# A change to a kernel

A Trainium2 kernel in Tile. Each change is traced through the code before it is run; then its result is given, and at the end why.

## The inputs

From the reference program:

~~~python
D_MODEL = 2048
BATCH = 1
SEQ = 256
DEPTH = 1
MEM_LEN = 256
RMS_EPS = 1e-6
MLSTM_HEADS = 4
MLSTM_WIDTH = D_MODEL // 2
MLSTM_V_DIM = MLSTM_WIDTH // MLSTM_HEADS
MLSTM_QK_DIM = MLSTM_V_DIM // 2
MLSTM_QK_WIDTH = MLSTM_HEADS * MLSTM_QK_DIM
MLSTM_CHUNK = 64
GATE_SOFTCAP = 15.0
RWKV_WIDTH = D_MODEL // 2
RWKV_HEAD = 64
RWKV_HEADS = RWKV_WIDTH // RWKV_HEAD
RWKV_DECAY_RANK = 64
RWKV_A_RANK = 64
RWKV_GATE_RANK = 160
RWKV_GN_EPS = 64e-5
MLSTM_COLS = (MLSTM_QK_WIDTH, MLSTM_QK_WIDTH, MLSTM_WIDTH, MLSTM_WIDTH, MLSTM_HEADS, MLSTM_HEADS)
RWKV_COLS = (RWKV_WIDTH, RWKV_WIDTH, RWKV_WIDTH, RWKV_DECAY_RANK, RWKV_A_RANK, RWKV_GATE_RANK)
MLSTM_TOTAL = sum(MLSTM_COLS)
RWKV_TOTAL = sum(RWKV_COLS)
GATE_TOTAL = 2 * D_MODEL
IN_COLS = MLSTM_TOTAL + RWKV_TOTAL + GATE_TOTAL
XATTN_HEADS = 4
XATTN_HEAD_DIM = 128
XATTN_WIDTH = XATTN_HEADS * XATTN_HEAD_DIM
D_FF = 4 * D_MODEL
CONV_WIDTH = 3
kernel_name = "hybrid_mlstm_rwkv7_gated_xattn_convffn"
~~~

The reference program's inputs, by name, type and shape:

~~~text
x: float32 [1, 256, 2048]
mem: float32 [1, 256, 2048]
mix_pre_norm: float32 [1, 2048]
w_in: float32 [1, 2048, 10536]
mlstm_b_i: float32 [1, 4]
mlstm_b_f: float32 [1, 4]
mlstm_head_norm: float32 [1, 1024]
rwkv_mu: float32 [1, 3360]
rwkv_w0: float32 [1, 1024]
rwkv_w_up: float32 [1, 64, 1024]
rwkv_a0: float32 [1, 1024]
rwkv_a_up: float32 [1, 64, 1024]
rwkv_g_up: float32 [1, 160, 1024]
rwkv_k_k: float32 [1, 1024]
rwkv_k_a: float32 [1, 1024]
rwkv_r_k: float32 [1, 16, 64]
rwkv_ln_g: float32 [1, 1024]
rwkv_ln_b: float32 [1, 1024]
w_branch_a: float32 [1, 1024, 2048]
w_branch_b: float32 [1, 1024, 2048]
w_mix_out: float32 [1, 2048, 2048]
mix_post_norm: float32 [1, 2048]
xattn_pre_norm: float32 [1, 2048]
mem_norm: float32 [1, 2048]
xattn_wq: float32 [1, 2048, 512]
xattn_wkv: float32 [1, 2048, 1024]
xattn_wo: float32 [1, 512, 2048]
xattn_post_norm: float32 [1, 2048]
ffn_pre_norm: float32 [1, 2048]
ffn_w_up: float32 [1, 2048, 16384]
ffn_conv_w: float32 [1, 3, 16384]
ffn_conv_b: float32 [1, 16384]
ffn_w_down: float32 [1, 8192, 2048]
ffn_post_norm: float32 [1, 2048]
~~~

## The kernel

This version passes the check below. Parts that the changes do not touch are left out, as marked.

~~~python
import math
from contextlib import ExitStack
import numpy as np
import concourse.bass as bass
import concourse.tile as tile
from concourse import mybir
F32 = mybir.dt.float32
F32R = mybir.dt.float32r
U8 = mybir.dt.uint8
AF = mybir.ActivationFunctionType
ALU = mybir.AluOpType
AX = mybir.AxisListType
P = 128
D = 2048
S = 256
# ... lines 16 to 18 left out
CAP = 15.0
DECAY = -math.exp(-0.5)
DFF = 8192
# ... lines 22 to 38 left out
NCON = _o
class Meter:
    def __init__(self, eng, fixed, per):
        self.eng, self.fixed, self.per, self.spent = eng, fixed, per, 0.0
    def __getattr__(self, name):
# ... lines 44 to 46 left out
        def call(out, *a, **k):
            n = 1
            for w in out.shape[1:]:
                n *= w
            self.spent += self.fixed + self.per * n
# ... lines 52 to 58 stand in the diff
        self.cd = self.ca = 0.0
        self.tick = 0
    def _piece(self, s):
        d0, a0 = self.dve.spent, self.act.spent
        try:
            next(s["gen"])
        except StopIteration:
            s["done"] = True
        self.cd -= self.dve.spent - d0
        self.ca -= self.act.spent - a0
        if s["done"]:
            for l in (self.bulk, self.back, self.chains):
                if s in l:
                    l.remove(s)
    def add(self, gen, chain=0, phase=0, back=False):
        s = {"gen": gen, "done": False, "gap": chain, "next": self.tick + phase}
        (self.chains if chain else self.back if back else self.bulk).append(s)
        return s
    def half(self):
        self.tick += 1
        self.cd = min(self.cd + self.RATE_D, self.CAP)
        self.ca = min(self.ca + self.RATE_A, self.CAP)
        if (self.bulk or self.back) and self.cd > 0 and self.ca > 0:
            self._piece((self.bulk or self.back)[0])
        for s in list(self.chains):
# ... lines 84 to 89 stand in the diff
                self._piece(self.bulk[0])
            elif s in self.back:
                self._piece(self.back[0])
            else:
                self._piece(s)
# ... lines 95 to 98 left out
def _layer(ctx, tc, nc, d, dbg):
    act, dve = Meter(nc.scalar, 200.0, 0.83), Meter(nc.vector, 70.0, 1.04)
# ... lines 101 to 107 stand in the diff
        return mp.tile(shape or [P, 8, S], dt, tag="U", bufs=7, name=name)
    def T2(name, shape=None, dt=F32):
        return mp.tile(shape or [P, 2, S], dt, tag="T2", bufs=6, name=name)
    def EV(name, shape=None):
        return mp.tile(shape or [P, 2, S], F32, tag="ev", bufs=1, name=name)
    def big(name, shape=None, dt=F32):
        return mp.tile(shape or [P, KD, S], dt, tag="big", bufs=2, name=name)
    def hT(name):
        return mp.tile([P, KD, S], F32R, tag="hT", bufs=2, name=name)
    def C(name, tag, shape=None, dt=F32):
        return mp.tile(shape or [P, S], dt, tag=tag, bufs=1, name=name)
    def small(name, shape, bufs=2):
        return mp.tile(shape, F32, tag="sm_" + name, bufs=bufs, name=name)
    def acc(name, shape=None):
        return pp.tile(shape or [P, 512], F32, tag="acc", bufs=4, name=name)
    def aux(name, shape=None):
        return pp.tile(shape or [P, 512], F32, tag="aux", bufs=4, name=name)
    def mm(out, lhsT, rhs, start=True, stop=True):
        pe.matmul(out, lhsT, rhs, start=start, stop=stop, skip_group_check=True)
    x0 = [U("x0"), U("x1")]
    xq = [x0[c // 4][:, c % 4 * 2:c % 4 * 2 + 2] for c in range(8)]
# ... lines 129 to 141 stand in the diff
    def ccol(n, w, o=0):
        return con[:, CC[n] + o:CC[n] + o + w]
    ident = ccol("id", 128)
# ... lines 145 to 147 left out
    ones = cp.tile([P, 1], F32, name="ones")
# ... lines 149 to 159 left out
        act.activation(hi, src, AF.Identity, scale=g)
        dve.scalar_tensor_tensor(lo, src, g, hi, op0=ALU.mult, op1=ALU.subtract)
    def bc(ap, n):
        return ap.unsqueeze(1).broadcast_to((ap.shape[0], n, ap.shape[1]))
    class Stat:
# ... lines 165 to 172 stand in the diff
            if self.n == 0:
                self.start()
                act.activation(self.acc, src, AF.Square)
            else:
                q = EV("sq")
# ... lines 178 to 200 stand in the diff
            self.src = [s for b in blocks for s in b["srcs"]]
            self.raw, self.st, self.nd, self.ns, self.nl = {}, {}, 0, 0, 0
# ... lines 203 to 209 stand in the diff
        def hi(self, upto):
# ... lines 211 to 217 stand in the diff
        def lo(self, upto):
# ... lines 219 to 225 stand in the diff
    def run():
# ... lines 227 to 233 stand in the diff
            if len(pend) >= 2:
                side.need(pend[-2])
# ... lines 236 to 238 left out
            if b["kind"] == "fm":
                banks = [b["pool"]("fm", [P, 2, S]) for _ in range((nm + 1) // 2)]
            else:
# ... lines 242 to 255 stand in the diff
                            o = banks[m // 2][:, m % 2]
                            a, c = wh[:, kj, m * P:(m + 1) * P], wl[:, kj, m * P:(m + 1) * P]
                            mm(o, a, xh, start=(first and m % 2 == 0), stop=False)
                            mm(o, a, xl, start=False, stop=False)
# ... lines 260 to 267 stand in the diff
                            mm(banks[t], a, wh[:, kj], start=first, stop=False)
# ... lines 269 to 278 stand in the diff
        return [d[name][blk, c] for c in range(d[name].shape[1])]
    hh, hl = hT("hh"), hT("hl")
    xs0 = lambda k: (hh[:, k], hl[:, k])
    st0 = Stat("st0")
    def x_piece(c):
        for j in range(2):
            split_gain(hh[:, c * 2 + j], hl[:, c * 2 + j], xq[c][:, j], pcol("mixg", c * 2 + j))
        if c == 0:
            st0.start()
            pool.tensor_mul(st0.acc, xq[c], xq[c])
        else:
            q = EV("sq")
            pool.tensor_mul(q, xq[c], xq[c])
# ... lines 292 to 301 stand in the diff
                                 op0=ALU.mult, op1=ALU.add)
    M, tasks = {}, {}
    def sm_evac(ps):
# ... lines 305 to 307 left out
        pr = EV("pr")
        dve.tensor_mul(pr, ps[0], bc(st0.rb, 2))
        wa, gl0 = C("wa", "m0"), C("gl0", "mt0")
# ... lines 311 to 313 left out
        pr = EV("pr")
        dve.tensor_mul(pr[:, 0], ps[1][:, 0], st0.rb)
        gl1 = C("gl1", "m1")
# ... lines 317 to 320 left out
        act.copy(R[0][0:4, 0], pr[32:36, 0])
        act.copy(R[0][0:4, 1], pr[64:68, 0])
# ... lines 323 to 329 stand in the diff
            for n in range(2):
                q = aux("zw")
# ... lines 332 to 334 left out
        at = U("at")
        M["at"] = at
        for p2 in range(4):
# ... lines 338 to 341 left out
            for j in range(2):
                p = p2 * 2 + j
                act.activation(at[:, p], q[:, j], AF.Sigmoid, bias=pcol("a0", p))
# ... lines 345 to 361 stand in the diff
        dve.tensor_copy(lm, lmf)
        yield
    cols = cp.tile([P, 8, 4], F32, name="cols")
    enm = cp.tile([P, 2, 4], F32, name="enm")
    CI = {(0, 0): 0, (0, 1): 1, (0, 2): 2, (0, 3): 3, (1, 2): 4, (1, 3): 5}
    def gates():
# ... lines 368 to 384 left out
        src, alt = R4[4], R4[5]
# ... lines 386 to 393 left out
        src, alt = R4[2], R4[3]
# ... lines 395 to 418 left out
        for dq in (1, 2, 3):
            for c in range(4):
                if c < dq:
# ... lines 422 to 427 stand in the diff
        for i, (v, h) in enumerate(((cl4, 0), (csr[1], 0), (csr[2], 0), (csr[3], 0), (csr[2], 1), (csr[3], 1),
# ... lines 429 to 453 left out
    def r_evac(hf):
        def gen(ps):
            if hf == 0:
                M["rr"] = U("rr")
            for g in range(2):
                pr = EV("pr")
                dve.tensor_mul(pr, ps[g], bc(st0.rb, 2))
                for j in range(2):
                    p = hf * 4 + g * 2 + j
                    shiftmix(M["rr"][:, p], pr[:, j], p)
                yield
        return gen
    def k_evac(hf):
        def gen(ps):
# ... lines 468 to 473 stand in the diff
                dve.tensor_mul(pr, ps[g], bc(st0.rb, 2))
                for j in range(2):
                    p = hf * 4 + g * 2 + j
                    shiftmix(kr[:, p, 0:S], pr[:, j], 8 + p)
                yield
# ... lines 479 to 484 stand in the diff
        KR, BK, at, lw, rr = M["KR"], M["BK"], M["at"], M["lw"], M["rr"]
        ss = slice(p0, p0 + 2)
        kt = U("kt", [P, 4, 2, S])
        k2, kk, nr, ep = (kt[:, i] for i in range(4))
        kr = BK.rearrange("p a c s t -> p a (c s t)")[:, ss, 0:S]
        f8 = lambda v: v.rearrange("p a (c t) -> p (a c) t", c=4)
        KR8, BK8 = (v[:, ss].rearrange("p a c s t -> p (a c) s t") for v in (KR, BK))
# ... lines 492 to 497 stand in the diff
            mm(q[:, j], ccol("bones", 128), nr[:, j])
# ... lines 499 to 506 left out
        act.activation(nr, nr, AF.Exp, scale=-0.5)
# ... lines 508 to 518 left out
        act.activation(nr, q, AF.Exp, scale=-1.0)
# ... lines 520 to 529 left out
        KR, BK = M["KR"], M["BK"]
# ... lines 531 to 572 left out
        yield
# ... lines 574 to 580 stand in the diff
                M["vT"] = U("vT")
            for g in range(2):
                p0 = hf * 4 + g * 2
                pr = EV("pr")
# ... lines 585 to 592 left out
    def bonus(hf):
        if hf == 0:
            M["bv"] = U("bv")
        for g in range(2):
            p0 = hf * 4 + g * 2
# ... lines 598 to 600 left out
            dve.tensor_mul(M["bv"][:, p0:p0 + 2], q, M["vT"][:, p0:p0 + 2])
            yield
# ... lines 603 to 609 stand in the diff
        bd = bc(ccol("bd", 64), 4).rearrange("p j (b s) -> p j b s", b=4)
        def lmask(l, k):
            return bc(lm[:, l, k], 4)
        def heads():
            for j in range(4):
                for e in range(2):
                    yield j, e
        ysb = None
        for c in range(4):
# ... lines 619 to 621 left out
            for j in range(4):
                pe.transpose(q[:, j], flat(BK[:, p0 + j, c]), ident)
            bkt = C("bkt", f"bkt{hf}", [P, 4, 128])
# ... lines 625 to 636 stand in the diff
            for o, src in ((m, M["CM"]), (mt, M["CT"])):
                v = src[:, :, u0:u0 + 4].rearrange("p s j -> p j s").unsqueeze(2).broadcast_to((P, 4, 4, 16))
                dve.tensor_mul(o.rearrange("p j (b s) -> p j b s", b=4), v, bd)
            uv = C("uv", f"uv{hf}", [P, 2, 4, 64])
            q = aux("vwin", [P, 4, 64])
            for j, e in heads():
                mm(q[E2[1 - e], j], vT[E2[e], p0 + j, c * 64:(c + 1) * 64], con[E2[e], e * 64:e * 64 + 64])
# ... lines 644 to 679 stand in the diff
            if c < 3:
                q2 = aux("Tn", [P, 4, 64])
# ... lines 682 to 725 left out
            for j in range(4):
                act.activation(z[:, j], q[:, j], AF.Identity, scale=pcol("lng", p0 + j), bias=pcol("lnb", p0 + j))
# ... lines 728 to 734 stand in the diff
            tasks["hb"] = side.add(hb_split(), back=True)
# ... lines 736 to 742 stand in the diff
                o = qk[:, i * 4 + g * 2:i * 4 + g * 2 + 2]
                if i == 0:
                    dve.tensor_mul(o, ps[g], bc(st0.rb, 2))
                else:
# ... lines 747 to 752 stand in the diff
                        mm(q[:, jt * 256:jt * 256 + 256 - jt * 128], qk[:, 4 + h, jt * 128:(jt + 1) * 128],
# ... lines 754 to 756 left out
        return gen
# ... lines 758 to 763 stand in the diff
            yield
        return gen
# ... lines 766 to 771 stand in the diff
            yield
            if n == 1:
                yield from mlstm()
# ... lines 775 to 812 left out
        for k2 in range(4):
# ... lines 814 to 826 left out
        for p2 in range(4):
# ... lines 828 to 831 left out
        def gen(ps):
            sg = [T2("sg") for _ in range(2)]
            M["sg", i, cb] = sg
            for g in range(2):
                dve.tensor_mul(sg[g], ps[g], bc(st0.rb, 2))
                act.activation(sg[g], sg[g], AF.Sigmoid)
                yield
# ... lines 839 to 857 left out
    def y_evac(b, st, key, gname):
        def gen(ps):
# ... lines 860 to 898 stand in the diff
        block("fm", W("w_in", 4 + hf), xs0, v_evac(hf))
    def drain_bulk():
# ... lines 901 to 907 stand in the diff
        o1 = block("tm", W("w_in", 10 + n), xs0, o_evac(n))
    def need_hb():
        for hf in range(2):
            side.need(tasks[hf])
        side.need(tasks["hb"])
    sty = Stat("sty")
    stm = Stat("stm", "ysb0")
    def mem_prep():
        M["mh"], M["ml"] = hT("mh"), hT("ml")
        ts = []
        for c in range(10):
# ... lines 919 to 921 left out
            if c >= 2:
# ... lines 923 to 926 left out
                stm.add(t)
# ... lines 928 to 949 stand in the diff
            sp.dma_start(M["xr"][i], d["x"][:, i * 8:i * 8 + 8])
# ... lines 951 to 954 left out
    for b in range(4):
        block("fm", W("w_mo", b), mo_xs, y_evac(b, sty, "z1", "postg"),
              before=load_x if b == 1 else None)
    stx = Stat("stx")
# ... lines 959 to 1010 stand in the diff
            q = aux("xo", [P, 2, S])
# ... lines 1012 to 1041 stand in the diff
            n = len(M["ac"])
            M["ac"].append(big("ac") if n < 2 else U("ac"))
        return M["ac"][k // 16][:, k % 16] if k < 32 else M["ac"][2 + (k - 32) // 8][:, (k - 32) % 8]
    def fu_evac(b):
        def gen(ps):
            us = [C("us", f"gr{g}", [P, 2, S]) for g in range(2)]
            tt = [[C("tg", f"m{j}") for j in range(2)], [C("tu", f"mt{j}") for j in range(2)]]
# ... lines 1049 to 1053 left out
            def taps(i):
                for j in range(2):
                    f = i * 64 + b * 2 + j
                    o, u = tt[i][j], us[i][:, j]
                    dve.scalar_tensor_tensor(o[:, 1:S], u[:, 0:S - 1], cv[:, 1, f:f + 1], o[:, 1:S],
# ... lines 1059 to 1064 stand in the diff
            dve.tensor_mul(us[1], ps[1], bc(stf.rb, 2))
            yield
# ... lines 1067 to 1072 left out
            yield
            for j in range(2):
# ... lines 1075 to 1083 stand in the diff
    def asplit(k):
        if k not in M["as"]:
            n = k // 2
            a = C("ah", AT[n % 2], [P, 2, S], F32R)
            b_ = C("al", AT[2 + n % 2], [P, 2, S], F32R)
            for j in range(2):
                split(a[:, j], b_[:, j], actile((k + j) % 64))
                M["as"][k + j] = (a[:, j], b_[:, j])
        return M["as"][k]
# ... lines 1093 to 1132 stand in the diff
    k, n = w.shape
# ... lines 1134 to 1137 left out
def constants():
    con = np.zeros((P, NCON), np.float32)
    i = np.arange(P)
    con[:, CC["id"]:CC["id"] + 128] = np.eye(P)
    same = (i[:, None] // 64) == (i[None] // 64)
# ... lines 1143 to 1167 left out
    put("xpostg", _ptile(f["xattn_post_norm"][0]))
    put("fpostg", _ptile(f["ffn_post_norm"][0]))
    put("mixg", _ptile(f["mix_pre_norm"][0]))
    put("xg", _ptile(f["xattn_pre_norm"][0]))
    put("mg", _ptile(f["mem_norm"][0]))
    put("fg", _ptile(f["ffn_pre_norm"][0]))
# ... lines 1174 to 1177 left out
    put("kk", _ptile(f["rwkv_k_k"][0]))
# ... lines 1179 to 1202 left out
    fu = f["ffn_w_up"][0].reshape(D, 2, 32, 256).transpose(0, 2, 1, 3).reshape(D, 2 * DFF)
# ... lines 1204 to 1219 left out
~~~

## The check

Each version is built for the chip and then run in the instruction-level simulator with its race detector on. The run must end, and the outputs must be finite and agree with the reference within bounds. A version can fail by a data race, a semaphore race, a deadlock, NaN or inf, wrong values, a read of memory that it has not written, or a refusal by the build. The simulator fills memory that was never written with NaN and refuses most reads of bytes that still belong to an earlier tile. Tile gives a tile its slot at its first write; tiles of one tag take their slots in the order in which the code first writes them, while other ready work may be reordered; a deadlock over slots is found when the kernel is built.

## Change 1, to the kernel above

~~~diff
--- before.py
+++ after.py
@@ -52,7 +52,7 @@
             return f(out, *a, **k)
         return call
 class Spread:
-    RATE_D, RATE_A, CAP = 720.0, 820.0, 1400.0
+    RATE_D, RATE_A, CAP = 600.0, 820.0, 1200.0
     def __init__(self, act, dve):
         self.act, self.dve = act, dve
         self.bulk, self.back, self.chains = [], [], []
@@ -84,6 +84,9 @@
             if self.tick >= s["next"] and self.cd > -700 and self.ca > -700:
                 self._piece(s)
                 s["next"] = self.tick + s["gap"]
+    def until(self, s, ready):
+        while not ready():
+            self._piece(s)
     def need(self, s):
         while s and not s["done"]:
             if s in self.bulk:
@@ -101,7 +104,7 @@
     pool, pe, sp = nc.gpsimd, nc.tensor, nc.sync
     side = Spread(act, dve)
     cp = ctx.enter_context(tc.tile_pool(name="cp", bufs=1))
-    wp = ctx.enter_context(tc.tile_pool(name="wp", bufs=3))
+    wp = ctx.enter_context(tc.tile_pool(name="wp", bufs=4))
     mp = ctx.enter_context(tc.tile_pool(name="mp", bufs=1))
     pp = ctx.enter_context(tc.tile_pool(name="pp", bufs=4, space=bass.MemoryType.PSUM))
     def U(name, shape=None, dt=F32):
@@ -129,13 +132,7 @@
     par = cp.tile([P, NPAR], F32, name="par")
     act.dma_start(par, d["par"])
     con = cp.tile([P, NCON], F32, name="con")
-    act.dma_start(con, d["con"])
     up = U("up", [P, 2, 1024])
-    gup = U("gup", [P, 2, 1024])
-    act.dma_start(up[0:65, 0], d["w_up"])
-    act.dma_start(up[64:128, 1], d["a_up"])
-    act.dma_start(gup[:, 0], d["g_up"][0:128])
-    act.dma_start(gup[0:32, 1], d["g_up"][128:160])
     lm = cp.tile([P, 2, 2, 64], U8, name="lm")
     def pcol(n, i=0, w=1):
         return par[:, PC[n] + i:PC[n] + i + w]
@@ -165,8 +162,8 @@
         def __init__(self, name, tag=None):
             self.name, self.tag = name, tag or "ysb1"
             self.rc = cp.tile([P, 2], F32, name=name + "_c")
-            self.rb = cp.tile([P, S], F32, tag="strb", bufs=2, name=name + "_b")
             self.n = 0
+            self.done = False
         def start(self):
             self.acc = C(self.name, self.tag, [P, 2, S])
         def add(self, src, eng=None):
@@ -178,23 +175,45 @@
                 act.activation(q, src, AF.Square)
                 (eng or dve).tensor_add(self.acc, self.acc, q)
             self.n += 1
-        def finish(self, ps=None):
-            ps = ps or aux
-            q = ps("st", [P, 2])
-            for t in range(2):
-                for j in range(2):
-                    mm(q[:, t:t + 1], self.acc[:, j, t * P:(t + 1) * P], ones, start=(j == 0), stop=(j == 1))
+        def fold(self):
+            dve.tensor_add(self.acc[:, 0], self.acc[:, 0], self.acc[:, 1])
+            self.parts = [self.acc[:, 0]]
+        def last(self, src, tag):
+            self.fold()
+            q = C("sql", tag, [P, 2, S])
+            act.activation(q, src, AF.Square)
+            self.parts += [q[:, 0], q[:, 1]]
+        def column(self):
+            q = aux("st", [P, 2])
+            for i, v in enumerate(self.parts):
+                for t in range(2):
+                    mm(q[:, t:t + 1], v[:, t * P:(t + 1) * P], ones, start=(i == 0 and t == 0),
+                       stop=(i == len(self.parts) - 1))
             rstd_of(self.rc, q, D)
-            yield
-            q = ps("stb", [P, S])
+            self.done = True
+        def row(self):
+            q = aux("stb", [P, S])
             for t in range(2):
                 mm(q[:, t * P:(t + 1) * P], self.rc[:, t:t + 1].broadcast_to((P, P)), ident)
-            dve.tensor_copy(self.rb, q)
+            return q
+        def column_of_sums(self, n=1):
+            self.fold()
+            for _ in range(n):
+                yield
+            self.column()
+            self.done = False
+            for _ in range(n):
+                yield
+            self.done = True
+        def finish(self, n=2):
+            yield from self.column_of_sums(n)
+            self.rb = cp.tile([P, S], F32, tag="strb", bufs=2, name=self.name + "_b")
+            dve.tensor_copy(self.rb, self.row())
             yield
     blocks = []
-    def block(kind, srcs, xs, evac, before=None, cols=512, pool_=None, pre=None):
+    def block(kind, srcs, xs, evac, before=None, cols=512, pool_=None, pre=None, bankwise=False, tail=0):
         blocks.append(dict(kind=kind, srcs=srcs, xs=xs, evac=evac, before=before, cols=cols,
-                           pool=pool_ or acc, pre=pre, task=None))
+                           pool=pool_ or acc, pre=pre, task=None, bankwise=bankwise, tail=tail))
         return blocks[-1]
     class Feed:
         def __init__(self):
@@ -203,7 +222,7 @@
         def dma(self, upto):
             while self.nd <= min(upto, len(self.src) - 1):
                 s = self.src[self.nd]
-                r = wp.tile(list(s.shape), F32, tag="raw", bufs=3, name="raw")
+                r = wp.tile(list(s.shape), F32, tag="raw", bufs=2, name="raw")
                 sp.dma_start(r, s)
                 self.raw[self.nd] = r
                 self.nd += 1
@@ -211,7 +230,7 @@
             while self.ns <= min(upto, len(self.src) - 1):
                 self.dma(self.ns)
                 r = self.raw[self.ns]
-                wh = wp.tile(list(r.shape), F32R, tag="wh", bufs=3, name="wh")
+                wh = wp.tile(list(r.shape), F32R, tag="wh", bufs=4, name="wh")
                 nc.scalar.copy(wh, r)
                 self.st[self.ns] = [wh, None]
                 self.ns += 1
@@ -219,7 +238,7 @@
             self.hi(upto)
             while self.nl <= min(upto, len(self.src) - 1):
                 r = self.raw.pop(self.nl)
-                wl = wp.tile(list(r.shape), F32R, tag="wl", bufs=3, name="wl")
+                wl = wp.tile(list(r.shape), F32R, tag="wl", bufs=4, name="wl")
                 nc.vector.tensor_sub(wl, r, self.st[self.nl][0])
                 self.st[self.nl][1] = wl
                 self.nl += 1
@@ -227,7 +246,7 @@
         feed = Feed()
         for c in range(8):
             sp.dma_start(xq[c], d["x"][:, c * 2:c * 2 + 2])
-            feed.dma(min(c, 2))
+            feed.dma(min(c, 1))
         i = 0
         pend = []
         for b in blocks:
@@ -242,14 +261,20 @@
                 banks = [b["pool"]("tm") for _ in range(2)]
             nk = sum(s.shape[1] for s in b["srcs"])
             k = 0
+            nt = len(b["srcs"]) if b["bankwise"] else b["tail"]
+            if nt:
+                b["srcs"], tail = b["srcs"][:-nt], b["srcs"][-nt:]
             for ci, s in enumerate(b["srcs"]):
                 if b["pre"]:
                     b["pre"](ci, feed)
                 feed.lo(i + 1)
-                feed.hi(i + 2)
+                side.half()
+                ahead = b["xs"](k)
+                feed.lo(i + 3)
+                feed.dma(i + 5)
                 wh, wl = feed.st.pop(i)
                 for kj in range(s.shape[1]):
-                    xh, xl = b["xs"](k)
+                    xh, xl = b["xs"](k) if kj else ahead
                     first, last = k == 0, k == nk - 1
                     if b["kind"] == "fm":
                         for m in range(nm):
@@ -260,8 +285,6 @@
                             mm(o, c, xh, start=False, stop=last)
                             if nm == 8 and m == 3:
                                 side.half()
-                                feed.lo(i + 2)
-                                feed.dma(i + 5)
                     else:
                         for t in range(2):
                             a, e = xh[:, t * P:(t + 1) * P], xl[:, t * P:(t + 1) * P]
@@ -269,10 +292,30 @@
                             mm(banks[t], e, wh[:, kj], start=False, stop=False)
                             mm(banks[t], a, wl[:, kj], start=False, stop=last)
                     k += 1
-                    side.half()
-                    feed.lo(i + 2)
-                    feed.dma(i + 5)
+                    if kj + 1 < s.shape[1]:
+                        side.half()
                 i += 1
+            if nt:
+                feed.lo(i + nt - 1)
+                steps = []
+                for s in tail:
+                    w = feed.st.pop(i)
+                    for kj in range(s.shape[1]):
+                        steps.append((w[0][:, kj], w[1][:, kj]) + tuple(b["xs"](k)))
+                        k += 1
+                    i += 1
+                for g, o in enumerate(banks):
+                    for si, (wh, wl, xh, xl) in enumerate(steps):
+                        for m in range(2):
+                            c = slice((g * 2 + m) * P, (g * 2 + m + 1) * P)
+                            mm(o[:, m], wh[:, c], xh, start=(b["bankwise"] and si == 0 and m == 0), stop=False)
+                            mm(o[:, m], wh[:, c], xl, start=False, stop=False)
+                            mm(o[:, m], wl[:, c], xh, start=False, stop=si == len(steps) - 1)
+                        if si % 2:
+                            side.half()
+                    if g == 0:
+                        feed.lo(i + 1)
+                feed.dma(i + 3)
             b["task"] = side.add(b["evac"](banks))
             pend.append(b["task"])
     def W(name, blk):
@@ -292,10 +335,18 @@
             pool.tensor_add(st0.acc, st0.acc, q)
     def pre_sm(ci, feed):
         if ci == 0:
-            x_piece(0)
-            feed.lo(0)
-        if ci + 1 < 8:
-            x_piece(ci + 1)
+            for c in range(3):
+                x_piece(c)
+                feed.lo(c)
+        if ci + 3 < 8:
+            x_piece(ci + 3)
+        if ci == 4:
+            sp.dma_start(con, d["con"])
+    def pre_r0(ci, feed):
+        if ci == 0:
+            sp.dma_start(up[0:65, 0], d["w_up"])
+        if ci == 1:
+            sp.dma_start(up[64:128, 1], d["a_up"])
     def shiftmix(out, pr, mi, rows=slice(0, P)):
         dve.tensor_scalar(out[rows], pr[rows], om[rows, mi:mi + 1], None, op0=ALU.mult)
         dve.scalar_tensor_tensor(out[rows, 1:S], pr[rows, 0:S - 1], pcol("mu", mi)[rows], out[rows, 1:S],
@@ -323,7 +374,9 @@
         tw = C("tw", "mt1")
         act.activation(tw[0:64], wa[0:64], AF.Tanh)
         pool.memset(tw[64:65], 1.0)
-        yield
+        side.add(sm_rest(tw, wa, gl0, gl1), back=True)
+        yield
+    def sm_rest(tw, wa, gl0, gl1):
         lw = U("lw", [P, 2, 1024])
         M["lw"] = lw
         for t in range(2):
@@ -345,17 +398,19 @@
             yield
         act.activation(gl0, gl0, AF.Sigmoid)
         act.activation(gl1[0:32], gl1[0:32], AF.Sigmoid)
-        gT = U("gT")
-        M["gT"] = gT
+        M["gl"] = gl0, gl1
+        yield from lmask_load()
+    def gate():
+        gl0, gl1 = M["gl"]
+        gT = M["gT"] = U("gT")
         for p2 in range(4):
+            w = M["gup"][p2]
             q = aux("zg", [P, 2, S])
             for j in range(2):
-                p = p2 * 2 + j
-                mm(q[:, j], gup[:, 0, p * P:(p + 1) * P], gl0, stop=False)
-                mm(q[:, j], gup[0:32, 1, p * P:(p + 1) * P], gl1[0:32], start=False)
+                mm(q[:, j], w[:, 0, j * P:(j + 1) * P], gl0, stop=False)
+                mm(q[:, j], w[0:32, 1, j * P:(j + 1) * P], gl1[0:32], start=False)
             act.copy(gT[:, p2 * 2:p2 * 2 + 2], q)
             yield
-        yield from lmask_load()
     def lmask_load():
         lmf = C("lmf", "bkt0", [P, 2, 2, 64])
         act.dma_start(lmf, d["lm"])
@@ -422,6 +477,8 @@
                     dve.tensor_scalar(csr[dq][:, c], cl4[:, c], wsum[:, c, dq:dq + 1], None, op0=ALU.add)
                 elif c < 2 * (dq // 2) + 2:
                     pool.tensor_copy(csr[dq][:, c], cl4[:, c])
+            yield
+        for _ in range(4):
             yield
         fl = lambda v: v.rearrange("p c t -> p (c t)")
         q8 = aux("gcol", [P, 8, 4])
@@ -468,6 +525,12 @@
             if hf == 0:
                 M["KR"] = big("KR", [P, 8, 4, 2, 64])
                 M["BK"] = big("BK", [P, 8, 4, 2, 64])
+            else:
+                side.need(tasks["gates"])
+                M["gup"] = [T2("gup") for _ in range(4)]
+                for p2, w in enumerate(M["gup"]):
+                    sp.dma_start(w[:, 0], d["g_up"][0:128, p2 * 256:p2 * 256 + 256])
+                    sp.dma_start(w[0:32, 1], d["g_up"][128:160, p2 * 256:p2 * 256 + 256])
             kr = M["BK"].rearrange("p a c s t -> p a (c s t)")
             for g in range(2):
                 pr = EV("pr")
@@ -479,6 +542,7 @@
             for g in range(2):
                 tasks["k"] = side.add(k_group(hf * 4 + g * 2), back=True)
             if hf == 1:
+                side.add(gate(), back=True)
                 side.add(inverses(), back=True)
         return gen
     def k_group(p0):
@@ -492,6 +556,7 @@
         for j in range(2):
             act.activation(kk[:, j], kr[:, j], AF.Identity, scale=pcol("kk", p0 + j))
         act.activation(nr, kk, AF.Square)
+        yield
         yield
         q = aux("ssk", [P, 2, S])
         for j in range(2):
@@ -574,7 +639,7 @@
     def start_rwkv():
         for hf in range(2):
             if M.get("inv") and ("v", hf) in M and hf not in tasks:
-                tasks[hf] = side.add(rwkv(hf), chain=2, phase=hf)
+                tasks[hf] = side.add(rwkv(hf), chain=3, phase=hf)
     def v_evac(hf):
         def gen(ps):
             if hf == 0:
@@ -603,7 +668,7 @@
     E2 = [slice(0, 64), slice(64, 128)]
     T = [cp.tile([P, 4, 64], F32, name=f"T{hf}") for hf in range(2)]
     def rwkv(hf):
-        KR, BK, vT, gT = M["KR"], M["BK"], M["vT"], M["gT"]
+        KR, BK, vT = M["KR"], M["BK"], M["vT"]
         sm, im = ccol("sm", 64), ccol("im", 64)
         p0 = hf * 4
         flat = lambda ap: ap.rearrange("p a t -> p (a t)")
@@ -625,12 +690,12 @@
             act.copy(bkt, q)
             gr = C("gr", f"gr{hf}", [P, 2, 4, 64])
             ab = C("ab", f"ab{hf}", [P, 2, 4, 64])
+            qs = [aux("gram", [P, 4, 128]) for _ in range(2)]
+            for j, e in heads():
+                mm(qs[e][:, j], flat(BK[E2[e], p0 + j, c]), flat(KR[E2[e], p0 + j, c]))
             for e in range(2):
-                q = aux("gram", [P, 4, 128])
-                for j in range(4):
-                    mm(q[:, j], flat(BK[E2[e], p0 + j, c]), flat(KR[E2[e], p0 + j, c]))
-                dve.tensor_mul(ab[:, e], q[:, :, 0:64], bc(sm, 4))
-                dve.tensor_mul(gr[:, e], q[:, :, 64:128], bc(im, 4))
+                dve.tensor_mul(ab[:, e], qs[e][:, :, 0:64], bc(sm, 4))
+                dve.tensor_mul(gr[:, e], qs[e][:, :, 64:128], bc(im, 4))
                 yield
             m, mt = C("m", f"m{hf}", [P, 4, 64]), C("mt", f"mt{hf}", [P, 4, 64])
             u0 = hf * 16 + c * 4
@@ -644,36 +709,37 @@
             for e in range(2):
                 act.copy(uv[E2[1 - e], e], q[E2[1 - e]])
             yield
-            xs_ = C("xs", f"xs{hf}", [P, 4, 64])
             for l in range(2):
                 q = aux("lv1", [P, 4, 64])
                 for j, e in heads():
                     mm(q[E2[e], j], ab[E2[e], e, j], m[E2[e], j])
-                t1 = C("t1", f"t1{hf}", [P, 4, 64])
-                act.copy(t1, q)
                 if l == 0:
+                    t1 = [uv[E2[e], e] for e in range(2)]
+                    act.copy(t1[0], q[E2[0]])
+                    dve.tensor_copy(t1[1], q[E2[1]])
+                else:
+                    act.copy(m, q)
+                    t1 = [m[E2[e]] for e in range(2)]
                     q = aux("X", [P, 4, 64])
                     for j, e in heads():
-                        mm(q[E2[e], j], ab[E2[1 - e], e, j], uv[E2[1 - e], e, j])
-                    act.copy(xs_, q)
-                elif c:
-                    q = aux("X0", [P, 4, 64])
-                    for j, e in heads():
-                        mm(q[E2[e], j], KR[E2[e], p0 + j, c, 0], T[hf][E2[e], j])
-                    dve.tensor_add(xs_, xs_, q)
+                        if c:
+                            mm(q[E2[e], j], KR[E2[e], p0 + j, c, 0], T[hf][E2[e], j], stop=False)
+                        mm(q[E2[e], j], ab[E2[1 - e], e, j], uv[E2[1 - e], e, j], start=(c == 0))
+                    act.copy(uv[E2[0], 0], q[E2[0]])
+                    dve.tensor_copy(uv[E2[1], 1], q[E2[1]])
                 yield
                 q = aux("lv2", [P, 2, 4, 64])
                 for j, e in heads():
                     if l == 0:
-                        mm(q[E2[e], 0, j], mt[E2[e], j], t1[E2[e], j])
-                    mm(q[E2[e], 1, j], t1[E2[e], j], mt[E2[e], j])
+                        mm(q[E2[e], 0, j], mt[E2[e], j], t1[e][:, j])
+                    mm(q[E2[e], 1, j], t1[e][:, j], mt[E2[e], j])
                 if l == 0:
                     dve.copy_predicated(m, lmask(l, 0), q[:, 0])
                 dve.copy_predicated(mt, lmask(l, 1), q[:, 1])
                 yield
             q = aux("U", [P, 4, 64])
             for j, e in heads():
-                mm(q[E2[e], j], mt[E2[e], j], xs_[E2[e], j])
+                mm(q[E2[e], j], mt[E2[e], j], uv[E2[e], e, j])
             act.copy(uv[E2[0], 0], q[E2[0]])
             dve.tensor_copy(uv[E2[1], 1], q[E2[1]])
             yield
@@ -728,7 +794,7 @@
             yield
             bvs = bv[:, p0:p0 + 4, tt * P:(tt + 1) * P]
             dve.tensor_add(bvs, bvs, z)
-            dve.tensor_mul(bvs, bvs, gT[:, p0:p0 + 4, tt * P:(tt + 1) * P])
+            dve.tensor_mul(bvs, bvs, M["gT"][:, p0:p0 + 4, tt * P:(tt + 1) * P])
             yield
         M["r", hf] = True
         if ("r", 1 - hf) in M:
@@ -736,7 +802,6 @@
     def q_evac(i):
         def gen(ps):
             if i == 0:
-                side.need(tasks["k"])
                 M["qk"] = U("qk")
             qk = M["qk"]
             for g in range(2):
@@ -747,6 +812,7 @@
                     dve.scalar_tensor_tensor(o, ps[g], 128 ** -0.5, bc(st0.rb, 2), op0=ALU.mult, op1=ALU.mult)
                 yield
             if i == 1:
+                side.need(tasks["gates"])
                 for h in range(4):
                     q = aux("sc", [P, 384])
                     for jt in range(2):
@@ -758,6 +824,7 @@
     def vm_evac(n):
         def gen(ps):
             if n == 0:
+                side.need(tasks["k"])
                 M["vm"] = U("vm", [P, 2, 1024])
             for t in range(2):
                 act.activation(M["vm"][:, t, n * 512:(n + 1) * 512], ps[t], AF.Copy, scale=st0.rc[:, t:t + 1])
@@ -766,6 +833,7 @@
     def o_evac(n):
         def gen(ps):
             if n == 0:
+                side.need(tasks["bon", 1])
                 M["so"] = U("so", [P, 2, 1024])
             for t in range(2):
                 act.activation(M["so"][:, t, n * 512:(n + 1) * 512], ps[t], AF.Sigmoid, scale=st0.rc[:, t:t + 1])
@@ -860,39 +928,90 @@
             if b == 0:
                 M[key] = [U("z0"), U("z1")]
             z = M[key][b // 2]
+            late = b == 3 and key == "z2"
+            if late:
+                st.add(ps[0])
+                st.last(ps[1], "gr0")
+                st.column()
             for g in range(2):
-                st.add(ps[g])
+                if not late:
+                    st.add(ps[g])
                 for j in range(2):
                     m = (b % 2) * 4 + g * 2 + j
                     act.activation(z[:, m], ps[g][:, j], AF.Copy, scale=pcol(gname, b * 4 + g * 2 + j))
-                yield
+                if g or not late:
+                    yield
+            if b == 3 and not late:
+                yield from st.column_of_sums()
         return gen
-    def residual(st, key, st2, hi, lo, gname, eng):
-        yield from st.finish()
-        z, xr = M[key], M["xr"]
-        def part(v, k2):
-            return v[k2 // 4][:, (k2 % 4) * 2:(k2 % 4) * 2 + 2]
-        for i in range(10):
-            if i < 8:
-                a = part(z, i)
-                dve.tensor_mul(a, a, bc(st.rb, 2))
-                eng.tensor_add(part(xr, i), part(xr, i), a)
-            if 1 <= i < 9:
-                for j in range(2):
-                    act.activation(hi[:, i * 2 - 2 + j], part(xr, i - 1)[:, j], AF.Identity, scale=pcol(gname, i * 2 - 2 + j))
-            if i >= 2:
-                for j in range(2):
-                    k = i * 2 - 4 + j
-                    dve.scalar_tensor_tensor(lo[:, k], part(xr, i - 2)[:, j], pcol(gname, k), hi[:, k],
+    def part(v, k2):
+        return v[k2 // 4][:, (k2 % 4) * 2:(k2 % 4) * 2 + 2]
+    class Residual:
+        def __init__(self, st, key, st2, hi, lo, gname, early):
+            self.a = (st, key, hi, lo, gname)
+            self.early, self.stats = early, None
+            self.st2, self.ready = st2, 0
+            self.task = side.add(self.run(), chain=2 if early else 0)
+        def run(self):
+            st, key, hi, lo, gname = self.a
+            z, xr = M[key], M["xr"]
+            for _ in range(10):
+                if st.done:
+                    break
+                yield
+            while not st.done:
+                side._piece(side.bulk[0])
+            rb = st.row()
+            def parts(i, js=(0, 1)):
+                for j in js:
+                    k = i * 2 + j
+                    act.activation(hi[:, k], part(xr, i)[:, j], AF.Identity, scale=pcol(gname, k))
+                for j in js:
+                    k = i * 2 + j
+                    dve.scalar_tensor_tensor(lo[:, k], part(xr, i)[:, j], pcol(gname, k), hi[:, k],
                                              op0=ALU.mult, op1=ALU.subtract)
-            yield
-        for k2 in range(8):
-            st2.add(part(xr, k2))
-            yield
-        yield from st2.finish()
+                self.ready = i + 1
+            if self.early:
+                yield
+            for i in range(8):
+                a, x = part(z, i), part(xr, i)
+                if i:
+                    dve.tensor_mul(a, a, bc(rb, 2))
+                    pool.tensor_add(x, x, a)
+                    if i > 1:
+                        parts(i - 1)
+                else:
+                    for j in range(2):
+                        dve.tensor_mul(a[:, j], a[:, j], rb)
+                        dve.tensor_add(x[:, j], x[:, j], a[:, j])
+                        parts(0, (j,))
+                if i > 1 and self.early:
+                    self.st2.add(part(xr, i - 2), pool)
+                yield
+            parts(7)
+            self.stats = side.add(self.squares(6 if self.early else 0), chain=1)
+            yield
+        def squares(self, i0):
+            for i in range(i0, 8):
+                self.st2.add(part(M["xr"], i), pool)
+                yield
+            for _ in range(2 if self.early else 4):
+                yield
+            yield from self.st2.finish(2 if self.early else 3)
+        def wait(self, n):
+            for _ in range(n):
+                if self.stats and self.stats["done"]:
+                    break
+                yield
+            side.need(self.task)
+            side.need(self.stats)
+        def tile(self, k):
+            n = min(k // 2 + 3, 8)
+            side.until(self.task, lambda: self.ready >= n)
+            return self.a[2][:, k], self.a[3][:, k]
     block("fm", [d["w_sm"][c] for c in range(8)], xs0, sm_evac, cols=384, pre=pre_sm)
     for hf in range(2):
-        block("fm", W("w_in", hf), xs0, r_evac(hf))
+        block("fm", W("w_in", hf), xs0, r_evac(hf), pre=pre_r0 if hf == 0 else None)
     for hf in range(2):
         block("fm", W("w_in", 2 + hf), xs0, k_evac(hf))
     for hf in range(2):
@@ -901,7 +1020,7 @@
         while side.bulk:
             side._piece(side.bulk[0])
     block("fm", W("w_in", 6), xs0, q_evac(0))
-    block("fm", W("w_in", 7), xs0, q_evac(1), before=lambda: [side.need(tasks[n]) for n in ("gates", ("bon", 0), ("bon", 1))])
+    block("fm", W("w_in", 7), xs0, q_evac(1), )
     for n in range(2):
         block("tm", W("w_in", 8 + n), xs0, vm_evac(n))
     for n in range(2):
@@ -928,22 +1047,21 @@
             yield
         yield from stm.finish()
     def start_mem():
-        tasks["mem"] = side.add(mem_prep(), chain=4)
+        tasks["mem"] = side.add(mem_prep(), chain=3)
     def gated(i, cb, before):
         xs = lambda k: (M[("ha", "hb")[i]][0][:, k], M[("ha", "hb")[i]][1][:, k])
         return block("fm", W("w_br", i * 4 + cb), xs, br_evac(i, cb), before=before)
-    NF = 2
+    AHEAD = 2
     for i in range(2):
-        for cb in range(4 + NF):
+        for cb in range(4 + AHEAD):
+            if cb >= AHEAD:
+                before = None
+                if cb == AHEAD:
+                    before = need_hb if i else lambda: side.need(o1["task"])
+                br = gated(i, cb - AHEAD, before)
             if cb < 4:
                 block("fm", W("w_in", 12 + i * 4 + cb), xs0, gate_evac(i, cb))
-            if cb >= NF:
-                before = None
-                if cb == NF:
-                    before = need_hb if i else lambda: side.need(o1["task"])
-                elif i and cb == 4:
-                    before = start_mem
-                br = gated(i, cb - NF, before)
+    br["before"] = start_mem
     def load_x():
         M["xr"] = [U("xr0"), U("xr1")]
         for i in range(2):
@@ -959,52 +1077,61 @@
     mxs = lambda k: (M["mh"][:, k], M["ml"][:, k])
     def start_res1():
         side.need(tasks["mem"])
-        drain_bulk()
         M["qh"] = big("qh", dt=F32R), big("ql", dt=F32R)
-        side.add(residual(sty, "z1", stx, M["qh"][0], M["qh"][1], "xg", nc.gpsimd))
+        M["res"] = Residual(sty, "z1", stx, M["qh"][0], M["qh"][1], "xg", True)
     def kx_evac(ps):
         M["kT"] = [T2("kT") for _ in range(2)]
         for g in range(2):
             dve.tensor_mul(M["kT"][g], ps[g], bc(stm.rb, 2))
         yield
     def qx_evac(ps):
+        yield from M["res"].wait(8)
         M["qT"] = [T2("qT") for _ in range(2)]
         for g in range(2):
             dve.tensor_mul(M["qT"][g], ps[g], bc(stx.rb, 2))
             yield
-        yield from softmax()
+        tasks["sm"] = side.add(stagger([softmax(h) for h in range(4)]), chain=1)
     def vx_evac(ps):
         M["xv"] = [C("xv", f"bkt{t}", [P, 512]) for t in range(2)]
         for t in range(2):
             act.activation(M["xv"][t], ps[t], AF.Copy, scale=stm.rc[:, t:t + 1])
         yield
-    def softmax():
+    def stagger(gens):
+        live, left = [], list(gens)
+        while live or left:
+            if left:
+                live.append(left.pop(0))
+            for g in list(live):
+                try:
+                    next(g)
+                except StopIteration:
+                    live.remove(g)
+            yield
+    def softmax(h):
         sc = 128 ** -0.5
         qT, kT = M["qT"], M["kT"]
-        M["pT"] = []
-        for h in range(4):
-            q = aux("xsc", [P, 2, S])
-            for t in range(2):
-                mm(q[:, t], qT[h // 2][:, h % 2, t * P:(t + 1) * P], kT[h // 2][:, h % 2])
-            mx = small("mx", [P, 2])
-            dve.tensor_reduce(mx, q, axis=AX.X, op=ALU.max)
-            dve.tensor_scalar(mx, mx, -sc, None, op0=ALU.mult)
-            pr = C("pr", f"gr{h % 2}", [P, 2, S])
-            ps_ = small("psum", [P, 2])
-            for t in range(2):
-                act.activation(pr[:, t], q[:, t], AF.Exp, scale=sc, bias=mx[:, t:t + 1], accum_out=ps_[:, t:t + 1])
-            dve.reciprocal(ps_, ps_)
-            for t in range(2):
-                dve.tensor_scalar(pr[:, t], pr[:, t], ps_[:, t:t + 1], None, op0=ALU.mult)
-            yield
-            q = aux("xpT", [P, 2, S])
-            for t in range(2):
-                for mt in range(2):
-                    pe.transpose(q[:, mt, t * P:(t + 1) * P], pr[:, t, mt * P:(mt + 1) * P], ident)
-            pT = C("pT", ("uv0", "uv1", "ab0", "ab1")[h], [P, 2, S])
-            dve.tensor_copy(pT, q)
-            M["pT"].append(pT)
-            yield
+        q = aux("xsc", [P, 2, S])
+        for t in range(2):
+            mm(q[:, t], qT[h // 2][:, h % 2, t * P:(t + 1) * P], kT[h // 2][:, h % 2])
+        mx = small("mx", [P, 2])
+        dve.tensor_reduce(mx, q, axis=AX.X, op=ALU.max)
+        dve.tensor_scalar(mx, mx, -sc, None, op0=ALU.mult)
+        yield
+        pr = C("pr", f"gr{h % 2}", [P, 2, S])
+        ps_ = small("psum", [P, 2])
+        for t in range(2):
+            act.activation(pr[:, t], q[:, t], AF.Exp, scale=sc, bias=mx[:, t:t + 1], accum_out=ps_[:, t:t + 1])
+        dve.reciprocal(ps_, ps_)
+        for t in range(2):
+            dve.tensor_scalar(pr[:, t], pr[:, t], ps_[:, t:t + 1], None, op0=ALU.mult)
+        yield
+        q = aux("xpT", [P, 2, S])
+        for t in range(2):
+            for mt in range(2):
+                pe.transpose(q[:, mt, t * P:(t + 1) * P], pr[:, t, mt * P:(mt + 1) * P], ident)
+        M["pT", h] = C("pT", ("uv0", "uv1", "ab0", "ab1")[h], [P, 2, S])
+        dve.tensor_copy(M["pT", h], q)
+        yield
     def xo():
         M["oT"] = U("oT", [P, 2, 4, S], F32R)
         for h2 in range(2):
@@ -1012,30 +1139,26 @@
             for j in range(2):
                 h = h2 * 2 + j
                 for mt in range(2):
-                    mm(q[:, j], M["xv"][mt][:, h * P:(h + 1) * P], M["pT"][h][:, mt], start=(mt == 0), stop=(mt == 1))
+                    mm(q[:, j], M["xv"][mt][:, h * P:(h + 1) * P], M["pT", h][:, mt], start=(mt == 0), stop=(mt == 1))
             split(M["oT"][:, 0, h2 * 2:h2 * 2 + 2], M["oT"][:, 1, h2 * 2:h2 * 2 + 2], q)
             yield
     block("fm", W("w_xk", 0), mxs, kx_evac, before=start_res1)
-    block("fm", W("w_xq", 0), lambda k: (M["qh"][0][:, k], M["qh"][1][:, k]), qx_evac, before=drain_bulk)
-    block("tm", W("w_xv", 0), mxs, vx_evac)
+    block("fm", W("w_xq", 0), lambda k: M["res"].tile(k), qx_evac)
+    xv = block("tm", W("w_xv", 0), mxs, vx_evac)
     st3 = Stat("st3")
     def need_o():
-        drain_bulk()
-        s = side.add(xo())
-        side.need(s)
+        side.need(tasks["sm"])
+        side.need(xv["task"])
+        side.need(side.add(xo()))
     for b in range(4):
-        block("fm", W("w_xo", b), lambda k: (M["oT"][:, 0, k], M["oT"][:, 1, k]), y_evac(b, st3, "z2", "xpostg"),
-              before=need_o if b == 0 else None)
+        xo3 = block("fm", W("w_xo", b), lambda k: (M["oT"][:, 0, k], M["oT"][:, 1, k]), y_evac(b, st3, "z2", "xpostg"),
+              before=need_o if b == 0 else None, bankwise=b == 3)
     stf = Stat("stf")
     def start_ffn():
         M["cv"] = C("cv", "ysb0", [P, 4, P])
         act.dma_start(M["cv"], d["conv"])
-        drain_bulk()
-        M["fh"], M["fl"] = hT("fh"), hT("fl")
-        r = residual(st3, "z2", stf, M["fh"], M["fl"], "fg", nc.gpsimd)
-        for _ in range(12):
-            next(r)
-        side.add(r)
+        side.need(xo3["task"])
+        M["res"] = Residual(st3, "z2", stf, hT("fh"), hT("fl"), "fg", False)
     M["ac"] = []
     def actile(k):
         while len(M["ac"]) <= (k // 16 if k < 32 else 2 + (k - 32) // 8):
@@ -1059,6 +1182,8 @@
                                              op0=ALU.mult, op1=ALU.add)
                     dve.scalar_tensor_tensor(o[:, 2:S], u[:, 0:S - 2], cv[:, 0, f:f + 1], o[:, 2:S],
                                              op0=ALU.mult, op1=ALU.add)
+            if b == 0:
+                yield from M["res"].wait(30)
             dve.tensor_mul(us[0], ps[0], bc(stf.rb, 2))
             yield
             base(0)
@@ -1075,9 +1200,16 @@
                 dve.tensor_mul(actile(b * 2 + j), tt[0][j], tt[1][j])
             yield
         return gen
+    def fu_xs(b):
+        def xs(k):
+            if b == 31 and k == 12:
+                asplit(0)
+                asplit(2)
+            return M["res"].tile(k)
+        return xs
     for b in range(32):
-        block("fm", W("w_fu", b), lambda k: (M["fh"][:, k], M["fl"][:, k]), fu_evac(b),
-              before=start_ffn if b == 0 else None)
+        fu = block("fm", W("w_fu", b), fu_xs(b), fu_evac(b),
+              before=start_ffn if b == 0 else None, pool_=aux if b == 2 else acc)
     sto = Stat("sto")
     AT = ["ab0", "ab1", "uv0", "uv1"]
     M["as"] = {}
@@ -1093,40 +1225,50 @@
     def ax(n):
         def xs(k):
             kk = n * 64 + k
+            if kk == 58:
+                side.need(fu["task"])
             if k % 2 == 0:
                 asplit(kk)
                 if kk + 2 < 128 and (k < 62 or n == 0):
                     asplit(kk + 2)
             return M["as"].pop(kk)
         return xs
-    def fd_evac0(ps):
-        M["z3"] = U("z3")
-        for g in range(4):
-            sto.add(ps[g])
-            for j in range(2):
-                act.activation(M["z3"][:, g * 2 + j], ps[g][:, j], AF.Copy, scale=pcol("fpostg", g * 2 + j))
-            yield
-    def fd_evac1(ps):
-        for g in range(4):
-            sto.add(ps[g])
-        yield from sto.finish(acc)
-        xr = M["xr"]
-        for g in range(4):
-            s2 = slice(g * 2, g * 2 + 2)
-            t = T2("ot")
-            for j in range(2):
-                dve.scalar_tensor_tensor(t[:, j], ps[g][:, j], pcol("fpostg", 8 + g * 2 + j), sto.rb,
-                                         op0=ALU.mult, op1=ALU.mult)
-            pool.tensor_add(xr[1][:, s2], xr[1][:, s2], t)
-            sp.dma_start(d["out"][:, 8 + g * 2:10 + g * 2], xr[1][:, s2])
-            a = M["z3"][:, s2]
-            dve.tensor_mul(a, a, bc(sto.rb, 2))
-            dve.tensor_add(xr[0][:, s2], xr[0][:, s2], a)
-            act.dma_start(d["out"][:, g * 2:g * 2 + 2], xr[0][:, s2])
-            yield
+    def fd_evac(n):
+        def gen(ps):
+            z = M["z3", n] = U("z3")
+            for g in range(4):
+                if n == 0 or g < 3:
+                    sto.add(ps[g])
+                else:
+                    sto.last(ps[3], "gr0")
+                    sto.column()
+                for j in range(2):
+                    act.activation(z[:, g * 2 + j], ps[g][:, j], AF.Copy, scale=pcol("fpostg", n * 8 + g * 2 + j))
+                if n == 0:
+                    yield
+            if n == 0:
+                return
+            rb, rs = sto.row(), cp.tile([P, S], F32, tag="strb", bufs=2, name="rs")
+            act.copy(rs, rb)
+            todo = ((dve, [(0, 2), (2, 2), (6, 2), (8, 2), (12, 2), (15, 1)]), (pool, [(4, 2), (10, 2), (14, 1)]))
+            for eng, units in todo:
+                def tiles(v, u):
+                    return v[u[0] // 8][:, u[0] % 8:u[0] % 8 + u[1]]
+                def scale(u):
+                    a = tiles([M["z3", 0], z], u)
+                    eng.tensor_mul(a, a, bc(rs if eng is pool else rb, u[1]))
+                scale(units[0])
+                for i, u in enumerate(units):
+                    if i + 1 < len(units):
+                        scale(units[i + 1])
+                    x = tiles(M["xr"], u)
+                    eng.tensor_add(x, x, tiles([M["z3", 0], z], u))
+                    (act if eng is pool else sp).dma_start(d["out"][:, u[0]:u[0] + u[1]], x)
+            yield
+        return gen
     for n in range(2):
-        block("fm", W("w_fd", n), ax(n), (fd_evac0, fd_evac1)[n], cols=1024, pool_=aux if n else acc,
-              before=drain_bulk)
+        block("fm", W("w_fd", n), ax(n), fd_evac(n), cols=1024, pool_=acc if n else aux,
+              tail=2 if n else 0)
     run()
     drain_bulk()
 def _blocks(w, cols):
~~~

### Trace

1. Hunks in order.
- Spread rates; new `until`.
- `wp` bufs 4; `con`, `up`, `gup` loads moved.
- `Stat`: `fold`, `last`, `column`, `row`, `finish`; `done`; `rb` allocated late (tag `strb`).
- `block` gets `bankwise`, `tail`; `raw` bufs 2, `wh`/`wl` bufs 4.
- `run`: prefetch reordered, tail loop.
- `pre_sm`, `pre_r0`: `con` on `sp` at ci 4, `up` in block r0.
- `sm_rest`, `gate` split off; `gup` as four T2 tiles; extra yields.
- `rwkv`: two gram tiles, `t1` held in `uv`/`m`, X and X0 in one PSUM group.
- `need` calls moved in the q, vm, o evacuations.
- `y_evac`, `Residual`; gate/branch block order; `start_mem`.
- Staggered softmax; `xo3` bankwise; fu block 2 on `aux`; `fd_evac` with tail 2.

2. Feed slots. At trip i the order is `lo(i+1)`, `lo(i+3)`, `dma(i+5)`, pop i. Live `wh`: i..i+3, four slots. `raw[i+5]` needs `raw[i+3]` released by `wl[i+3]`, which needs the matmuls of i-1, already written. Trip 0: `pre_sm` writes `lo(0..2)`, then `lo(3)`, `dma(5)`. No cycle. Space: 3+3+3 tiles become 2+4+4, one more tile; tags `xs`, `t1` go. The total cannot be formed from the printed lines.

Bankwise `w_xo` block 3: chunk shapes are left out. nk is 4 (`oT[:, 0, k]`), so nt is at most 4 and `lo(i+nt-1)` fits. After bank 0, `feed.lo(i + 1)` (i already advanced) holds nt+2 `wh` tiles. With two-row chunks nt = 2 and four slots suffice; the fd tail has nothing left to fetch, since `upto` is clamped.

3. Moved `con` load. Readers of `con`: `ident`, `ccol`, and direct slices such as `con[E2[e], e * 64:e * 64 + 64]` in vwin. First printed reader is `row()` in `st0.finish`, or `sm_evac`, both after chunk 4 of the sm block. Lines 145 to 159 (setup around `ident`, `ones`, `om`) are left out, so a read of `con` there cannot be ruled in or out. `up` is written at ci 0 and 1 of block r0 and read in `sm_rest`. `sm_rest` is added only near the end of `sm_evac`, after the pieces at lines 305 to 322 and presumably the yields of `finish(2)` (five pieces). By ci 1's `pre`, block r0 has made about two `half()` calls. The loads are traced first.

4. `column`. `q` is [P,2]; only the matmul with i=0, t=0 has start. The Trainium skill, PSUM — Partial Sum Buffer, states that the first flag clears the bits of the whole bank on the quadrants written, and that a later unflagged matmul overwrites where the bit is clear. So (0,1) overwrites column 1, and parts 1 and 2 add. `last`: `acc` holds seven groups for z2, folded into `acc[:, 0]`, plus `q[:, 0]`, `q[:, 1]`: all 16 row tiles are summed once. In fd: 4+3 adds, then `last(ps[3])`. Sum complete.

5. Tail and bankwise flags. Bankwise: start on si 0, m 0 of each bank; m 1 overwrites on cleared bits. fd tail: `bankwise` False, so no start; the main loop opened the banks at k 0. `last` never fires in the main loop, and stop comes at the final step. Column slices `(g*2+m)*P` match `banks[m // 2][:, m % 2]`.

6. rwkv gram. `heads()` interleaves e=0 and e=1 row tiles into `qs[0]` and `qs[1]`, separate tiles and banks. Reads follow as before.

7. rwkv levels. l=0: `t1` lands in `uv[E2[e], e]`; V sits in `uv[E2[1 - e], e]`, disjoint partitions. lv2 at l=0 reads `t1`, then updates `m`, `mt`. l=1: lv1 reads `m`, `act.copy(m, q)` overwrites it; lv2 at l=1 reads `m` only as `t1`. X overwrites `uv[E2[e], e]` after its l=0 readers, and U reads X there. The data flow matches the old one, provided lines 682 to 725 do not read `m`.

8. The X group. For c=0 one matmul per (j,e), start True, as before. For c≥1, each (j,e) issues:
`mm(q[E2[e], j], KR[E2[e], ...], T[hf][E2[e], j], stop=False)`, operands on partitions `E2[e]`;
`mm(q[E2[e], j], ab[E2[1 - e], e, j], uv[E2[1 - e], e, j], start=(c == 0))`, operands on partitions `E2[1 - e]`.
Bits: the pair is adjacent, so the start of (j+1,e) clears only finished columns. Arithmetic is right if they serialise.
Do the two matmuls share a row tile? For c=1, j=0, e=0: the first uses rows 0–63, the second rows 64–127; both write partitions 0–63, columns 0–63 of one bank. Different row tiles, same bank, same quadrants 0 and 1, same bytes. The Trainium skill, TensorE: Matmul & The Clock Gate, states that matmuls on different row groups run concurrently, starting about 4 ns apart, though in program order. The PSUM page reports that two TensorE writes from different row tiles of one tiling mode into one bank × quadrant collide: an error at four or more columns; here there are 64. Tile gives two TensorE instructions queue order only, which does not cover row tiles. No other engine's instruction stands between the two `mm` calls, so nothing makes the second wait.
The old code kept them apart: X in `aux("X")`, X0 in `aux("X0")`, joined by `dve.tensor_add(xs_, xs_, q)`. In vwin, lv1 and U the two row tiles go to different partition halves, hence different quadrants. This pair is new, and it occurs for c=1,2,3, eight times each, in both `hf` chains.

9. `gup`, `gT`. `gup` is loaded in `k_evac(1)` after `need(tasks["gates"])`; `gate()` is queued ahead of `inverses()` in `back`, which runs first-in first-out, and `rwkv` starts only on `M.get("inv")`. So `M["gT"]` is written before the read. `M["gl"]` comes from `sm_rest`, earlier in the same list. Tags `mt0` and `m1` (gl0, gl1) are freed by `gate()` before `rwkv` writes `mt`, `m`.

10. Later places. `Residual` keeps `rb` in an `aux` slot, read by VectorE only; `pool.tensor_add(x, x, a)` is SBUF. `tile(k)` waits for `ready >= min(k//2+3, 8)`; `parts(7)` gives 8. `squares(6)` completes adds 0..5 made in the loop. Softmax: `pr` of head 2 takes `gr0` in round 3, after head 0's transposes in round 2; `mx` bufs 2 likewise. Final units cover 0–1, 2–3, 6–7, 8–9, 12–13, 15 and 4–5, 10–11, 14: all 16; GpSimd reads `rs` in SBUF. fd block 0 takes four `aux` slots; `side.need(fu["task"])` at kk 58 uses `acc` banks. U and `aux` slot counts depend on unprinted lines and remain a possible build deadlock.

11. Weighing. Certain on every schedule: the unordered cross-row-tile pair into one bank and quadrant at rwkv c=1 (step 8). Possible but not shown: slot deadlock or SBUF space at build, an early `con` read. The run is expected to stop with a PSUM bank conflict reported as a data race.

Verdict before the run: it fails with a data race (chance of passing: 30 in 100).

### Result

The version failed with a data race.

~~~text
PsumBankConflict: PSUM bank conflict (core 0): PE WRITE(X_3892) and the earlier PE WRITE(X_3892) both use PSUM bank 7, partitions 0-31, and nothing orders them: the earlier instruction is PE instruction #2475 and engine PE is only synchronized with PE instructions through #2432. PSUM collision: two Tensor Engine matmuls from different row tiles (stationary operands at SBUF partitions 0 and 64, tiling mode 64x64) write the same PSUM bank quadrant (partitions 0-63 and 0-63) without ordering. The PE array runs different row tiles of one tiling mode concurrently; on trn2 this is NRT error 1004 (PSUM_COLLISION) at 4 or more fp32 columns per matmul and silently wrong sums at 1-2 columns.
Prior Instruction I-3893 :  PE Matmult out=[dt.float32@X_3892_set:[[256, 64], [1, 64]]] in=[dt.float32@T0_89_set:[[256, 64], [1, 64]], dt.float32@KR_1336_set+128:[[4096, 64], [1, 64]]] start_tensor_calc=True stop_tensor_calc=False tile_size=(64, 64) tile_position=(0, 0) 
Current Instruction I-3894 :  PE Matmult out=[dt.float32@X_3892_set:[[256, 64], [1, 64]]] in=[dt.float32@uv_3710_set+32768:[[512, 64], [1, 64]], dt.float32@ab_3609_set+32768:[[512, 64], [1, 64]]] start_tensor_calc=False stop_tensor_calc=True tile_size=(64, 64) tile_position=(64, 0) 
~~~

## Trying a fix

Step 8 found this. X_3892 in bank 7 is its `aux("X")` tile. #2475 is the earlier write, I-3893, on `T0_89` and `KR_1336` (row tile 0); I-3894 reads `uv_3710` and `ab_3609` (row tile 64). PE is synchronized only through #2432. The two products need separate tiles.

~~~diff
--- before.py
+++ after.py
@@ -723,9 +723,13 @@
                     q = aux("X", [P, 4, 64])
                     for j, e in heads():
-                        if c:
-                            mm(q[E2[e], j], KR[E2[e], p0 + j, c, 0], T[hf][E2[e], j], stop=False)
-                        mm(q[E2[e], j], ab[E2[1 - e], e, j], uv[E2[1 - e], e, j], start=(c == 0))
+                        mm(q[E2[e], j], ab[E2[1 - e], e, j], uv[E2[1 - e], e, j])
                     act.copy(uv[E2[0], 0], q[E2[0]])
                     dve.tensor_copy(uv[E2[1], 1], q[E2[1]])
+                    if c:
+                        q = aux("X0", [P, 4, 64])
+                        for j, e in heads():
+                            mm(q[E2[e], j], KR[E2[e], p0 + j, c, 0], T[hf][E2[e], j])
+                        for e in range(2):
+                            dve.tensor_add(uv[E2[e], e], uv[E2[e], e], q[E2[e]])
                 yield
                 q = aux("lv2", [P, 2, 4, 64])
~~~

Each of `X` and `X0` now takes one row tile per partition half, and a bank passes on only after its readers. `X` is already read out when `X0` is first written, so no extra live `aux` tile is held across a yield, and SBUF use is unchanged. The sum in `uv` is complete before `U`. The risk is a later fault this stop hid, around `Residual` or the w_xo tail, or in a left-out line. Chance of passing: 77 in 100.

The patched version passed the check.

The pass confirms that separate `X` and `X0` tiles cure the fault in the simulator; the patched version was not run on a chip. A wait that orders the two writes in one bank would also meet the rule; no run tried it. That `X` is read out before `X0` is written holds for the order of the code only: the tiles are separate, and the matmuls of `X0` do not depend on the copies out of `X`. The patch gives up the single PSUM group for c ≥ 1, which now needs a second `aux` tile and two VectorE adds, while `xs_` stays removed. The other hunks passed together, and no run tested one alone.

## Why change 1 failed

The rule that decides the case comes from the Trainium skill, PSUM — Partial Sum Buffer: different row tiles of one tiling mode must not write one bank × quadrant unordered, since they run concurrently. A run of the failing version on a chip would be expected to fail too (not run). Before the change, separate tiles `X` and `X0`, joined by a VectorE add into `xs_`, protected these lines.

The trace in hindsight. Step 8 decided it, and its count of eight pairs for each c and each `hf` holds.

Step 4 holds: `st.add(ps[0])` gives the seventh group for z2, so 14 + 2 = 16 row tiles.

Steps 2, 3, 7 and 10 rested in part on left-out lines (chunk shapes, early `con` reads, yield counts, readers of `m`, slot counts). The failing version was built, which settles space and slot deadlock for it. The patched version, which differs from it only in the X group, passed, which settles the rest in the simulator. No run showed a second fault.

To carry over. When two matmuls write one PSUM bank, as when two products are merged into one accumulation group, compare the start partitions of their operands: if they differ while the tiling mode is the same and the outputs share a bank and quadrant, the matmuls are different row tiles and queue order does not separate them. This holds whether or not they write the same bytes.
